# A change to a kernel

A Trainium2 kernel in raw Bass. Each change is traced through the code before it is run; then its result is given, and at the end why.

## The inputs

From the reference program:

~~~python
D_MODEL = 1024
BATCH = 1
SEQ = 512
DEPTH = 2
DEC_BATCH = 8
DEC_SEQ = 8
PAST_LEN = 2048
PAGE_SIZE = 128
N_A = DEPTH // 2
N_B = DEPTH - N_A
MEM_W = D_MODEL // 4
H_MEM = 4
MEM_HD = MEM_W // H_MEM
N_MEM = 256
RET_HD = 128
H_RET = (D_MODEL - MEM_W) // RET_HD
RET_W = H_RET * RET_HD
RET_CHUNK = 128
V_HD = 128
H_MLA = (D_MODEL - MEM_W) // V_HD
MLA_W = H_MLA * V_HD
Q_LORA = 384
KV_LORA = 256
NOPE = 128
ROPE = 64
Q_BLOCK = 128
D_FF = 4 * D_MODEL
ROPE_BASE = 10000.0
EPS = 1e-6
kernel_name = 'yoco_retention_mla_memory_decoder_step'
F32 = jnp.float32
~~~

The reference program's inputs, by name, type and shape:

~~~text
x_prompt: float32 [1, 512, 1024]
x_sample: float32 [8, 8, 1024]
mem_prompt: float32 [1, 256, 1024]
state_ret: float32 [1, 8, 6, 128, 128]
cache_mla: float32 [160, 128, 320]
cache_mem_k: float32 [2, 8, 256, 4, 64]
cache_mem_v: float32 [2, 8, 256, 4, 64]
page_table: int32 [8, 16]
a_norm1: float32 [1, 1024]
a_w_in: float32 [1, 1024, 3328]
a_w_out: float32 [1, 1024, 1024]
b_norm1: float32 [1, 1024]
b_w_in: float32 [1, 1024, 640]
b_q_norm: float32 [1, 384]
b_w_qb: float32 [1, 384, 1152]
b_w_out: float32 [1, 1024, 1024]
kv_norm: float32 [1024]
w_dkv: float32 [1024, 320]
kv_a_norm: float32 [256]
w_uk: float32 [6, 256, 128]
w_uv: float32 [6, 256, 128]
mem_norm: float32 [2, 1024]
w_mem_k: float32 [2, 1024, 256]
w_mem_v: float32 [2, 1024, 256]
mlp_norm: float32 [2, 1024]
w_up: float32 [2, 1024, 4096]
w_down: float32 [2, 4096, 1024]
final_norm: float32 [1024]
~~~

## The kernel

This version passes the check below. Parts that the changes do not touch are left out, as marked.

~~~python
from contextlib import ExitStack
import numpy as np
import concourse.bass as bass
from concourse import mybir
F32 = mybir.dt.float32
F32R = mybir.dt.float32r
I32 = mybir.dt.int32
ALU = mybir.AluOpType
ACT = mybir.ActivationFunctionType
AX = mybir.AxisListType.X
P = 128
D = 1024
KD = D // P
SEQ, NB, TS = 512, 8, 8
NS = NB * TS
ROWS = SEQ + NS
HALF = ROWS // 2
RT = SEQ // P
DEPTH = 2
H_MEM, MEM_HD, NMEM, MEM_W = 4, 64, 256, 256
H_RET, RET_W = 6, 768
H_MLA, Q_LORA, KV, NOPE, ROPE = 6, 384, 256, 128, 64
# ... lines 23 to 25 left out
NPAGES = PAST // PAGE
EPS = 1e-6
MLA_SCALE = float(NOPE + ROPE) ** -0.5
MEM_SCALE = float(MEM_HD) ** -0.5
# ... lines 30 to 38 left out
M_MEM = 0
M_Z = M_MEM + 4 * DEPTH
M_OUT = [0, 0]
M_MLP = [0, 0]
M_OUT[0] = M_Z + 2 + 4 * H_RET
# ... lines 44 to 47 left out
M_OUT[1] = M_QB + H_MLA + H_MLA // 2
# ... lines 49 to 52 left out
LAP = 2 * GROUP
G_A1, G_MEM, G_MLP, G_KVN, G_B1, G_FIN, G_BQ, G_KVA = 0, 8, 24, 40, 48, 56, 64, 67
N_GAIN = 69
BASE = 16512
TILE = ROWS * 4
ACTS = KD * TILE
A_RES = BASE
A_XH = A_RES + ACTS
A_XL = A_XH + ACTS
A_MH = A_XL + ACTS
A_ML = A_MH + ACTS
# ... lines 64 to 66 left out
A_KT = A_WL + NSPLIT * KD * P * 4
A_MROW = A_KT + DEPTH * 2 * NMEM * 4
A_IDENT = A_MROW + DEPTH * 2 * 512 * 4
A_ONES = A_IDENT + 512
A_GAIN = A_ONES + 512
A_VEC = A_GAIN + 288
A_RSTD = A_VEC + 256
A_SS = A_RSTD + TILE
# ... lines 75 to 80 left out
class Count:
    def __init__(self, sem):
        self.sem, self.n, self.lap, self.i, self.at = sem, 0, 0, None, 0
    def enter(self, i, lap):
        self.i, self.lap, self.at = i, lap, self.n
    def leave(self, laps):
        assert self.n - self.at == self.lap, (self.n - self.at, self.lap)
        self.n, self.i = self.at + laps * self.lap, None
    def value(self):
        return self.n if self.i is None else self.i * self.lap + self.n
def at(pos, i, lap=LAP):
    return pos if i is None else i * lap + pos
def halves(ap):
    return ap.rearrange("p (a b) -> p a b", a=2)
def build(nc, t, o):
    with ExitStack() as ctx:
        def sb(name, shape, dtype, where):
            size = int(np.prod(shape[1:])) * 4
            assert where >= BASE and where % 32 == 0 and where + size <= SB_END, (name, where, size)
            return nc.alloc_sbuf_tensor_at(name, shape, dtype, offset=where)
        def sem(name):
            return ctx.enter_context(nc.semaphore(name))
        res = sb("res", [P, KD, ROWS], F32, A_RES)
        xh = sb("xh", [P, KD, ROWS], F32R, A_XH)
        xl = sb("xl", [P, KD, ROWS], F32R, A_XL)
        mh = sb("mh", [P, KD, ROWS], F32R, A_MH)
        ml = sb("ml", [P, KD, ROWS], F32R, A_ML)
# ... lines 108 to 111 left out
        mrow = sb("mrow", [P, DEPTH, 2, 2 * MEM_W], F32, A_MROW)
        ident = sb("ident", [P, P], F32, A_IDENT)
        ones = sb("ones", [P, P], F32, A_ONES)
        gain = sb("gain", [P, N_GAIN], F32, A_GAIN)
        rstd = sb("rstd", [P, ROWS], F32, A_RSTD)
        ss = sb("ss", [P, ROWS], F32, A_SS)
        sq = sb("sq", [P, ROWS], F32, A_SQ)
        t1 = sb("t1", [P, ROWS], F32, A_T1)
        t2 = sb("t2", [P, ROWS], F32, A_T2)
        qm = sb("qm", [P, 2, ROWS], F32, A_QM)
        def area(start):
            where = [start]
            def take(name, shape, dtype=F32):
                w = where[0]
                where[0] += (int(np.prod(shape[1:])) * 4 + 31) // 32 * 32
# ... lines 127 to 133 stand in the diff
        takeA = area(A_FREE)
        ropeC = takeA("ropeC", [P, ROWS])
        ropeS = takeA("ropeS", [P, ROWS])
        maskA = takeA("maskA", [P, H_RET, P])
# ... lines 138 to 158 left out
        memT = sb("memT", [P, KD, NMEM], F32, z0)
# ... lines 160 to 172 left out
        for layer in range(DEPTH):
# ... lines 174 to 199 left out
        uv = sb("uv", [P, 2, H_MLA, P], F32, A_KT)
        CH = 8 * CKR * 4
        pages = [sb(f"pages{n}", [P, 2, 4, CKR], F32, (A_RAW + n * CH) if n < 2 else (A_XH + (n - 2) * CH)) for n in range(6)]
        cTs = [sb(f"cTs{n}", [P, 2, 3, CHUNK], F32, (A_ML, A_RAW + 2 * CH)[n]) for n in range(2)]
        S = sb("S", [P, PAST + NEW], F32, A_XH + 4 * CH)
        sPT = sb("sPT", [P, NPAGES, P], F32, A_RSTD)
# ... lines 206 to 219 stand in the diff
        dve_own, act_own, pool_own = sem("dve_own"), sem("act_own"), sem("pool_own")
        xT_ready = sem("xT_ready")
        xT_taken = sem("xT_taken")
        x_hi, x_lo = sem("x_hi"), sem("x_lo")
        sq_ready, sq_used = sem("sq_ready"), sem("sq_used")
# ... lines 225 to 233 stand in the diff
        ms_kc = [sem(f"ms_kc{n}") for n in range(4)]
        ms_vc = [sem(f"ms_vc{n}") for n in range(4)]
        ms_q, ms_tr, ms_kT = sem("ms_q"), sem("ms_tr"), sem("ms_kT")
        ms_sc, ms_max, ms_exp, ms_ptr, ms_pt, ms_pv, ms_o, ms_otr, ms_hi, ms_lo = (
            sem(f"ms_{n}") for n in ("sc", "max", "exp", "ptr", "pt", "pv", "o", "otr", "hi", "lo"))
        s0_in = sem("s0_in")
        s_out = sem("s_out")
        r_rows, r_act, r_dve, r_kv, r_os, r_state, r_o, r_osb = (
            sem(f"r_{n}") for n in ("rows", "act", "dve", "kv", "os", "state", "o", "osb"))
        r_cent, r_sq, r_var, r_std, r_mix, r_hi, r_lo = (
            sem(f"r_{n}") for n in ("cent", "sq", "var", "std", "mix", "hi", "lo"))
        b_in, uk_in, uk_tr, uk_T = sem("b_in"), sem("uk_in"), sem("uk_tr"), sem("uk_T")
        c_done = sem("c_done")
        c_tr, c_row = sem("c_tr"), sem("c_row")
        qa_hi, qa_lo, qr_ready = sem("qa_hi"), sem("qa_lo"), sem("qr_ready")
        ab_ps, ab_taken = sem("ab_ps"), sem("ab_taken")
# ... lines 250 to 260 stand in the diff
            return w[0:k * P, col:col + P].rearrange("(k p) n -> p k n", p=P)
        @block.sync
        def _(sp):
            def load(m, src, i=None, k=KD):
# ... lines 265 to 270 stand in the diff
                        load(M_MEM + 4 * layer + 2 * which + j, wcols(w[layer], P * j))
            wa = t["a_w_in"][0]
            for j in range(2):
                load(M_Z + j, wcols(wa, 4 * RET_W + P * j))
# ... lines 275 to 277 left out
            def out_and_mlp(layer, w_out):
                for j in range(KD):
                    load(M_OUT[layer] + j, wcols(w_out, P * j))
                m0 = M_MLP[layer]
                up, down = t["w_up"][layer], t["w_down"][layer]
                with sp.Fori(0, NGROUP) as i:
                    for j in range(GROUP):
                        load(m0 + j, up[:, bass.ds(i * (GROUP * P) + j * P, P)].rearrange("(k p) n -> p k n", p=P), i)
                    for j in range(KD):
                        load(m0 + GROUP + j, down[bass.ds(i * (GROUP * P), GROUP * P), P * j:P * j + P].rearrange("(k p) n -> p k n", p=P), i)
# ... lines 288 to 291 left out
            sp.wait_ge(wlo_ready, m - NRAW + 1)
            kr_w = t["w_dkv"][:, KV:CKR].rearrange("(k p) n -> p k n", p=P)
            for n in range(2):
                sp.dma_start(raw[:, m % NRAW, :, 64 * n:64 * n + 64], kr_w).then_inc(w_loaded[m % NRAW], 16)
# ... lines 296 to 300 left out
            for j in range(H_MLA // 2):
                m = M_QB + H_MLA + j
                sp.wait_ge(wlo_ready, m - NRAW + 1)
                for n in range(2):
                    c = (NOPE + ROPE) * (2 * j + n) + NOPE
                    sp.dma_start(raw[:, m % NRAW, 0:3, 64 * n:64 * n + 64],
# ... lines 307 to 312 stand in the diff
        for m in range(M_END):
            total[m % NRAW] += 32 if m in double else 16
            loaded_value[m] = total[m % NRAW]
        def k_tiles(m):
            return 3 if M_QB <= m < M_OUT[1] else KD
        @block.gpsimd
        def _(pool):
# ... lines 320 to 331 stand in the diff
                d = dst[:, :] if len(dst.shape) == 2 else dst[:, :, :]
                pool.dma_start(d, src).then_inc(consts_in, 16)
# ... lines 334 to 353 left out
            pool.wait_ge(kv_rows, 8)
# ... lines 355 to 368 left out
            pool.wait_ge(s_out, 32 * H_RET)
            pool.wait_ge(r_lo, H_RET)
# ... lines 371 to 373 left out
            pool.wait_ge(acc_ready, M_QB)
# ... lines 375 to 383 left out
            for c in range(2):
                pool.dma_start(uv[:, c, :, :], t["w_uv"][:, P * c:P * c + P, :].rearrange("h p n -> p h n")).then_inc(uv_in, 16)
            pool.wait_ge(table_in, 16)
            pool.wait_ge(acc_ready, M_OUT[1])
            for n in range(16):
# ... lines 389 to 427 stand in the diff
                pe.wait_ge(sq_used, squares)
# ... lines 429 to 438 stand in the diff
                    for kk in range(2):
                        for r in range(2):
                            last = pe.transpose(ps[:, b, 256 * kk + P * r:256 * kk + P * r + P],
                                                memrow[:, r, P * (2 * n + kk):P * (2 * n + kk) + P], ident[:, :])
                elif n < 4 + KD:
                    for r in range(RT):
                        last = pe.transpose(ps[:, b, P * r:P * r + P], xrow[:, r, P * (n - 4):P * (n - 4) + P], ident[:, :])
                else:
                    for kk in range(KD):
# ... lines 448 to 453 stand in the diff
                for j in range(4):
# ... lines 455 to 462 stand in the diff
                for r in range(2):
# ... lines 464 to 472 stand in the diff
                if k == 0:
                    pe.wait_ge(acc_free, M_OUT[layer])
# ... lines 475 to 506 left out
            def mem_samples(layer, side):
                mb, bank = mem[layer], 4
                kc, vc, kcT, qb = mb["kc"], mb["vc"], mb["kcT"], mb["qblk"]
                def keys(b):
# ... lines 511 to 513 left out
                    elif layer == 0:
                        pe.wait_ge(std_ready, 2)
                        pe.wait_ge(kv_rows, 8)
# ... lines 517 to 555 left out
                G = 2 * layer
# ... lines 557 to 579 left out
            def ret_rows(h):
                zq, zk, zv = (z[:, h % 2, x, :] for x in range(3))
                pe.wait_ge(acc_free, M_Z + 2 + 4 * h + 3)
# ... lines 583 to 625 left out
            for h in range(1, H_RET):
                for part in range(4):
                    z_tile(h, part)
                    (ret_rows, ret_kv, ret_out, ret_var)[part](h - 1)
            last_head = (ret_rows, ret_kv, ret_out, ret_var)
            for k in range(12):
# ... lines 632 to 642 stand in the diff
                m0, h0 = M_MLP[layer], GROUP * NGROUP * layer
                def group(i, base):
                    for j in range(GROUP):
                        dense(m0 + base + j, tiles(xh), tiles(xl), i=i, k=KD,
                              ready=(x_lo, lambda kk: x0 + kk + 1) if j == 0 else None)
                    for j in range(KD):
                        dense(m0 + base + GROUP + j, tiles(mh), tiles(ml), i=i, k=KD,
# ... lines 650 to 656 stand in the diff
            stats(34)
            for j in range(5):
                dense(M_BIN + j, tiles(mh), tiles(ml), ready=(mem_lo, lambda kk: 16 + kk + 1) if j == 0 else None)
# ... lines 660 to 665 left out
            def turn(n):
# ... lines 667 to 672 left out
                if n <= RT:
                    rows = P if n < RT else NS
                    for c in range(2):
                        pe.transpose(ps[0:rows, bank, P * c:P * c + P], cT[:, c, P * n:P * n + rows], ident[:, :])
                    pe.transpose(ps[0:rows, bank, 2 * P:2 * P + 64], krT[0:64, P * n:P * n + rows], ident[0:64, 0:64]).then_inc(c_tr, 1)
# ... lines 678 to 701 left out
            def p_scores(n):
# ... lines 703 to 705 left out
                if n >= 3:
                    pe.wait_ge(p_exp, n - 2)
# ... lines 708 to 713 left out
            def p_values(i):
                pe.wait_ge(p_pt, H_MLA * (i + 1))
# ... lines 716 to 724 left out
            for n in range(UNITS_P):
# ... lines 726 to 728 left out
                if n >= 2:
                    pe.wait_ge(p_pt, n - 1)
# ... lines 731 to 737 left out
            pe.wait_ge(l_q, 1)
            def l_transposes(n, bb):
# ... lines 740 to 742 left out
                if x >= 2:
                    pe.wait_ge(l_evA, x - 1)
                    pe.wait_ge(l_evB, x - 1)
                s = 3 * (x % 2)
                pg = pages[n % 6]
# ... lines 748 to 752 left out
            def l_scores(n):
                pair = n // 4
                pe.wait_ge(l_evA, 2 * n + 2)
                pe.wait_ge(l_evB, 2 * n + 2)
                if n >= 2:
                    pe.wait_ge(l_S, n - 1)
                if pair and n % 4 == 0:
                    pe.wait_ge(l_newS, pair)
                if pair and n % 4 == 1:
                    pe.wait_ge(l_ol, pair)
# ... lines 763 to 769 left out
            def l_back(pair):
                pe.wait_ge(l_o, pair + 1)
# ... lines 772 to 777 left out
            for pair in range(4):
# ... lines 779 to 788 left out
                pe.wait_ge(l_S, 4 * pair + 3)
# ... lines 790 to 802 left out
                pe.wait_ge(l_evA, sets)
                pe.wait_ge(l_evB, sets)
                pe.wait_ge(l_exp, pair + 1)
# ... lines 806 to 809 left out
                pe.transpose(ps[0:NEW, 5, 0:P], S[:, PAST:PAST + NEW], ident[:, :]).then_inc(l_ptr, 1)
                pe.wait_ge(l_S, 4 * pair + 4)
                for kt in range(NPAGES):
                    if kt % 4 == 0:
# ... lines 814 to 821 stand in the diff
                              start=False, stop=True)
                last.then_inc(l_pv, 1)
            l_back(3)
            pe.wait_ge(l_ol, 4)
            pe.wait_ge(uv_in, 32)
            for h in range(H_MLA):
                if h >= 2:
# ... lines 829 to 848 stand in the diff
            own = Count(act_own)
            def do(ins, count=own):
                ins.then_inc(count.sem, 1)
                count.n += 1
# ... lines 853 to 859 stand in the diff
                if m >= 2 or i is not None:
                    act.wait_ge(acc_ready, at(m - 1, i))
                k = k_tiles(m)
                do(f(wh[:, m % 2, 0:k, :], raw[:, m % NRAW, 0:k, :], ACT.Copy), C[whi_ready])
            def squares(src, n=ROWS):
                if C[sq_ready].n:
                    act.wait_ge(sq_used, C[sq_ready].n)
                do(f(sq[:, 0:n], src, ACT.Square), C[sq_ready])
            def root(nth, width, out, n=HALF):
                act.wait_ge(ss_ps, nth)
                if n == HALF:
                    do(f(halves(out), ps[:, 4:6, 0:HALF], ACT.Sqrt, bias=EPS, scale=1.0 / width), C[std_ready])
                else:
# ... lines 873 to 899 stand in the diff
                    act.wait_ge(me_max, u0 + k + 1)
                    v = 16 * (k % 2)
                    if k >= 2:
                        act.wait_ge(me_tr, u0 + k - 1)
                    for b in range(2):
                        do(f(mb["E"][:, k % 2, b, :], ps[:, k % 2, 256 * b:256 * b + 256], ACT.Exp,
                             bias=vec[:, v + 4 + b:v + 5 + b], scale=MEM_SCALE, accum_out=vec[:, v + 8 + b:v + 9 + b]),
# ... lines 907 to 917 left out
            def mem_samples(layer, side):
# ... lines 919 to 926 left out
                def heads(G):
                    g = G % 2
                    act.wait_ge(ms_otr, G + 1)
                    for a in range(2):
                        for j in range(2):
                            src = ps[64 * a:64 * a + 64, 7, P * j:P * j + P].rearrange("p (b h t) -> p b h t", b=4, h=H_MEM)[:, :, 2 * j + a, :]
                            dst = mh[64 * a:64 * a + 64, 6 + j, SEQ + 32 * g:SEQ + 32 * g + 32].rearrange("p (b t) -> p b t", b=4)
                            do(f(dst, src, ACT.Copy), C[ms_hi])
                G = 2 * layer
# ... lines 936 to 966 left out
            def z_tile(h, part):
                m = M_Z + 2 + 4 * h + part
                w_head(m + 1)
                if part == 3:
                    act.wait_ge(acc_free, m + 1)
# ... lines 972 to 982 left out
            def out_and_mlp(layer, g_next):
                for j in range(KD):
                    w_head(M_OUT[layer] + j + 1)
                    act.wait_ge(acc_free, M_OUT[layer] + j + 1)
                    squares(res[:, j, :])
                    head(xh[:, j, :], res[:, j, :], G_MLP + 8 * layer + j, C[x_hi])
                root((3, 7)[layer], D, rstd[:, :])
                m0 = M_MLP[layer]
                def group(base, i=None):
                    last = i is None
                    for j in range(GROUP):
                        w_head(m0 + base + j + 1, i)
                        act.wait_ge(acc_free, at(m0 + base + j + 1, i))
                        do(f(t2[:, :], t1[:, :], ACT.Square))
                        do(f(mh[:, j, :], t2[:, :], ACT.Copy), C[h_hi])
                    for j in range(KD):
                        m = m0 + base + GROUP + j
                        if m + 1 < M_END:
                            w_head(m + 1, i)
                        if last:
                            act.wait_ge(acc_free, m + 1)
# ... lines 1004 to 1009 stand in the diff
                    group(0, i)
                for c in (own, C[whi_ready], C[h_hi]):
                    c.leave(NGROUP - 1)
                group(LAP * (NGROUP - 1))
# ... lines 1014 to 1018 left out
            for m in range(M_KV, M_QB):
                w_head(m + 1)
                act.wait_ge(acc_free, m + 1)
# ... lines 1022 to 1033 left out
            def p_exponentials(n):
                if n >= RT * H_MLA:
                    return
                keys, v = P * (n // H_MLA + 1), 16 * (n % 3)
                act.wait_ge(p_max, n + 1)
                if n >= 3:
                    act.wait_ge(p_tr, n - 2)
                do(f(mE[:, n % 3, 0:keys], ps[:, n % 3, 0:keys], ACT.Exp, bias=vec[:, v + 1:v + 2], scale=MLA_SCALE,
                     accum_out=vec[:, v + 2:v + 3]), C[p_exp])
            p_exponentials(0)
# ... lines 1044 to 1054 stand in the diff
                if n >= 2:
                    act.wait_ge(l_sc, n - 1)
                s = 3 * (x % 2)
                do(f(cTs[n % 2][:, bb, 0, :], ps[:, s, :], ACT.Copy))
# ... lines 1059 to 1061 left out
            for pair in range(4):
# ... lines 1063 to 1074 left out
                    l_ev(4 * pair + 4, 1)
                act.wait_ge(l_max, pair + 1)
                do(f(S[:, :], S[:, :], ACT.Exp, bias=vec[:, 33:34], scale=MLA_SCALE, accum_out=vec[:, 34:35]), C[l_exp])
# ... lines 1078 to 1090 stand in the diff
            def do(ins, count=own):
# ... lines 1092 to 1101 stand in the diff
                k = k_tiles(m)
                do(tt(wl[:, m % 2, 0:k, :], raw[:, m % NRAW, 0:k, :], wh[:, m % 2, 0:k, :].bitcast(F32), ALU.subtract), C[wlo_ready])
            def tail(dst, src, g, hi, count):
                do(stt(dst, src, gain[:, g:g + 1], hi.bitcast(F32), ALU.mult, ALU.subtract), count)
            def add_squares(first, n=ROWS):
                dve.wait_ge(sq_ready, C[sq_used].n + 1)
                if first is None:
                    do(tt(ss[:, 0:n], ss[:, 0:n], sq[:, 0:n], ALU.add), C[sq_used])
                else:
                    if first:
                        dve.wait_ge(ss_ps, first)
                    do(copy(ss[:, 0:n], sq[:, 0:n]), C[sq_used])
            def invert(nth, out):
                dve.wait_ge(std_ready, nth)
                do(dve.reciprocal(out, out))
# ... lines 1117 to 1151 stand in the diff
                w_tail(M_Z + j + 1)
                scaled(M_Z + j, qm[:, j, :], rstd[:, :])
            def mem_queries(layer):
# ... lines 1155 to 1181 left out
            def mem_samples(layer, side):
# ... lines 1183 to 1206 left out
                G = 2 * layer
# ... lines 1208 to 1244 left out
            def ret_kv(h):
# ... lines 1246 to 1251 left out
                for half in range(2):
                    part = s0[:, 4 * half:4 * half + 4, :]
# ... lines 1254 to 1264 left out
            def z_tile(h, part):
                m = M_Z + 2 + 4 * h + part
                w_tail(m + 1)
                dst = z[:, h % 2, part, :]
                if part < 2:
                    dve.wait_ge(acc_ready, m + 1)
# ... lines 1271 to 1291 left out
            def add_residual(m, j, i=None):
                dve.wait_ge(acc_ready, at(m + 1, i))
                do(tt(halves(res[:, j, :]), halves(res[:, j, :]), acc(m), ALU.add), C[acc_free])
            def out_and_mlp(layer, g_next):
                for j in range(KD):
# ... lines 1297 to 1299 left out
                    dve.wait_ge(x_hi, C[x_lo].n + 1)
# ... lines 1301 to 1303 left out
                def group(base, i=None):
                    last = i is None
                    for j in range(GROUP):
                        m = m0 + base + j
                        w_tail(m + 1, i)
                        dve.wait_ge(acc_ready, at(m + 1, i))
                        do(stt(halves(t1[:, :]), acc(m), 0.0, halves(rstd[:, :]), ALU.max, ALU.mult), C[acc_free])
                        dve.wait_ge(h_hi, at(h0 + base // 2 + j + 1, i, GROUP))
                        do(tt(ml[:, j, :], t2[:, :], mh[:, j, :].bitcast(F32), ALU.subtract), C[h_lo])
                    for j in range(KD):
# ... lines 1314 to 1317 left out
                        if last:
                            add_squares((3, 7)[layer] if j == 0 else None)
                            if g_next is not None:
                                dve.wait_ge(x_hi, C[x_lo].n + 1)
# ... lines 1322 to 1330 left out
            for kk in range(KD):
                if kk == 1:
                    invert(4, rstd[:, :])
                dve.wait_ge(mem_hi, 16 + kk + 1)
                tail(ml[:, kk, :], res[:, kk, :], G_B1 + kk, mh[:, kk, :], C[mem_lo])
            def rotary(m, out, r, signal):
                dve.wait_ge(acc_ready, m + 1)
# ... lines 1338 to 1375 left out
            for k in range(12):
                mem_step(1, k)
                if k <= RT:
                    rows = P if k < RT else NS
# ... lines 1380 to 1397 left out
            def p_maxima(n):
                if n >= RT * H_MLA:
                    return
                i, v = n // H_MLA, 16 * (n % 3)
                dve.wait_ge(p_sc, n + 1)
                last = ps[:, n % 3, P * i:P * i + P]
                do(tt(last, last, diag[:, :], ALU.add))
                do(dve.reduce_max(vec[:, v:v + 1], ps[:, n % 3, 0:P * (i + 1)], AX))
                do(ts(vec[:, v + 1:v + 2], vec[:, v:v + 1], -MLA_SCALE, None, ALU.mult), C[p_max])
            def p_outputs(i):
                dve.wait_ge(p_pv, i + 1)
                for c, h0, nh, bank, col in P_PARTS:
                    do(copy(ql[:, c, h0:h0 + nh, P * i:P * i + P], ps[:, bank, col:col + P * nh].rearrange("p (h r) -> p h r", r=P)),
                       C[p_o] if (c, h0, nh, bank, col) == P_PARTS[-1] else own)
            p_maxima(0)
# ... lines 1413 to 1423 stand in the diff
            def l_ev(n, bb):
                x = 2 * n + bb
# ... lines 1426 to 1431 left out
            for pair in range(4):
# ... lines 1433 to 1439 left out
                dve.wait_ge(l_S, 4 * pair + 4)
# ... lines 1441 to 1445 left out
                dve.wait_ge(l_exp, pair + 1)
# ... lines 1447 to 1452 left out
                dve.wait_ge(l_pv, pair + 1)
                do(ts(sO[:, :], ps[:, 7, 0:KV], vec[:, 35:36], None, ALU.mult), C[l_o])
                dve.wait_ge(l_otr, pair + 1)
                for bb in range(2):
                    b = 2 * pair + bb
                    for c in range(2):
                        do(copy(ql[:, c, :, SEQ + TS * b:SEQ + TS * b + TS],
                                ps[:, 7, 256 + P * c + 64 * bb:256 + P * c + 64 * bb + H_MLA * TS].rearrange("p (h t) -> p h t", t=TS)),
                           C[l_ol] if bb and c else own)
# ... lines 1462 to 1476 stand in the diff
        pos = np.concatenate([np.arange(SEQ), np.tile(PAST + np.arange(TS), NB)]).astype(f)
        inv = (f(10000.0) ** (-np.arange(half, dtype=f) / f(half))).astype(f)
# ... lines 1479 to 1528 left out
~~~

## The check

Each version is built for the chip and then run in the instruction-level simulator with its race detector on. The run must end, and the outputs must be finite and agree with the reference within bounds. A version can fail by a data race, a semaphore race, a deadlock, NaN or inf, wrong values, a read of memory that it has not written, or a refusal by the build. The simulator fills memory that was never written with NaN and refuses most reads of bytes that still belong to an earlier tile. The race detector takes semaphore waits and drains, with what follows from them, as order. Queue order serves between TensorE's matmuls and transposes, except in the row-tile case below; on another engine it does not order a compute instruction's write after an earlier compute instruction's read, whatever the distance. It also counts as data races, when nothing orders them, two engines on one PSUM bank and 32-partition quadrant, reads included; two matmuls from different row tiles of one tiling mode into one bank and quadrant; and two Pool instructions in which different Q7 cores both read or both write the same 16 partitions, the cores being counted from each operand's start partition. A wait on an engine's compute instruction covers its earlier compute instructions. Most reads of SBUF or PSUM bytes last written under another tensor's name are refused, padding included.

## Change 1, to the kernel above

~~~diff
--- before.py
+++ after.py
@@ -127,7 +127,7 @@
                 return sb(name, shape, dtype, w)
             take.where = where
             return take
-        take = area(A_MH)
+        take = area(A_XH)
         xrow = take("xrow", [P, RT, D])
         xsrow = take("xsrow", [NS, D])
         memrow = take("memrow", [P, 2, D])
@@ -206,14 +206,14 @@
         sPTn = sb("sPTn", [NEW, P], F32, A_RSTD + NPAGES * P * 4)
         sO = sb("sO", [P, KV], F32, A_QM)
         table = sb("table", [1, NB * NPAGES], I32, A_QM + 2 * TILE - 512)
-        ytmp = sb("ytmp", [P, KD, ROWS], F32, A_MH)
-        yrow = [sb(f"yrow{n}", [P, D], F32, A_XH + n * D * 4) for n in range(RT + 1)]
+        ytmp = sb("ytmp", [P, KD, ROWS], F32, A_XH)
+        yrow = [sb(f"yrow{n}", [P, D], F32, A_MH + n * D * 4) for n in range(RT + 1)]
         vec = sb("vec", [P, 64], F32, A_VEC)
         ps = ctx.enter_context(nc.psum_tensor("ps", [P, 8, 512], F32))
         def acc(m, n=HALF):
             return ps[:, 2 * (m % 2):2 * (m % 2) + 2, 0:n]
         consts_in = sem("consts_in")
-        x_in = sem("x_in")
+        mem_in, x_in, gain_in = sem("mem_in"), sem("x_in"), sem("gain_in")
         w_loaded = [sem(f"w_loaded{s}") for s in range(NRAW)]
         whi_ready, wlo_ready = sem("whi_ready"), sem("wlo_ready")
         acc_ready, acc_free = sem("acc_ready"), sem("acc_free")
@@ -225,9 +225,8 @@
         h_hi, h_lo = sem("h_hi"), sem("h_lo")
         ss_ps, std_ready = sem("ss_ps"), sem("std_ready")
         mem_hi, mem_lo = sem("mem_hi"), sem("mem_lo")
-        kv_tile = sem("kv_tile")
         kv_rows_ps, kv_rows = sem("kv_rows_ps"), sem("kv_rows")
-        out_dma = sem("out_dma")
+        out_dma, y_out = sem("out_dma"), sem("y_out")
         gate_tanh = sem("gate_tanh")
         me_sc, me_max, me_exp, me_norm = sem("me_sc"), sem("me_max"), sem("me_exp"), sem("me_norm")
         me_tr, me_pt, me_pv, me_hi, me_lo = sem("me_tr"), sem("me_pt"), sem("me_pv"), sem("me_hi"), sem("me_lo")
@@ -250,11 +249,12 @@
         p_sc, p_max, p_exp, p_norm, p_tr, p_pt, p_pv, p_o = (
             sem(f"p_{n}") for n in ("sc", "max", "exp", "norm", "tr", "pt", "pv", "o"))
         pg_in = [sem(f"pg_in{n}") for n in range(6)]
+        l_pg = sem("l_pg")
         uv_in, table_in = sem("uv_in"), sem("table_in")
         l_q, l_tr, l_evA, l_evB, l_sc, l_S, l_new, l_newS, l_max, l_exp, l_ptr, l_pt, l_pv, l_o, l_otr, l_ol = (
             sem(f"l_{n}") for n in ("q", "tr", "evA", "evB", "sc", "S", "new", "newS", "max", "exp", "ptr", "pt", "pv", "o", "otr", "ol"))
         uv_ps, uv_hi, uv_lo = sem("uv_ps"), sem("uv_hi"), sem("uv_lo")
-        y_ready, y_tr, y_row_act, y_row_dve = sem("y_ready"), sem("y_tr"), sem("y_row_act"), sem("y_row_dve")
+        y_ready, y_rms, y_inv, y_tr, y_row_act, y_row_dve = sem("y_ready"), sem("y_rms"), sem("y_inv"), sem("y_tr"), sem("y_row_act"), sem("y_row_dve")
         block = ctx.enter_context(nc.Block())
         n_out = [0]
         def wcols(w, col, k=KD):
@@ -265,6 +265,9 @@
                 if m >= NRAW or i is not None:
                     sp.wait_ge(wlo_ready, at(m - NRAW + 1, i))
                 sp.dma_start(raw[:, m % NRAW, 0:k, :], src).then_inc(w_loaded[m % NRAW], 16)
+            sp.dma_start(ident[:, :], t["c_ident"]).then_inc(mem_in, 16)
+            for n in range(2):
+                sp.dma_start(memrow[:, n, :], t["mem_prompt"][0, P * n:P * n + P, :]).then_inc(mem_in, 16)
             for layer in range(DEPTH):
                 for which, w in enumerate((t["w_mem_k"], t["w_mem_v"])):
                     for j in range(2):
@@ -307,6 +310,12 @@
                                  wq[:, c:c + 64].rearrange("(k p) n -> p k n", p=P)).then_inc(w_loaded[m % NRAW], 16)
             sp.wait_ge(l_pv, 4)
             out_and_mlp(1, t["b_w_out"][0])
+            for n in range(RT + 1):
+                sp.wait_ge(y_row_dve, n + 1)
+                sp.wait_ge(y_row_act, n + 1)
+                dst = o["y_p"][0, P * n:P * n + P, :] if n < RT else o["y_s"].rearrange("b t d -> (b t) d")
+                sp.dma_start(dst, yrow[n][0:P if n < RT else NS, :]).then_inc(y_out, 16)
+            sp.wait_ge(y_out, 16 * (RT + 1))
         loaded_value = {}
         double = {M_KV + 2} | {M_QB + H_MLA + j for j in range(H_MLA // 2)}
         total = [0] * NRAW
@@ -320,12 +329,10 @@
             def put(dst, src):
                 pool.dma_start(dst, src).then_inc(out_dma, 16)
                 n_out[0] += 1
-            for n in range(2):
-                pool.dma_start(memrow[:, n, :], t["mem_prompt"][0, P * n:P * n + P, :]).then_inc(x_in, 16)
-            for n in range(RT):
-                pool.dma_start(xrow[:, n, :], t["x_prompt"][0, P * n:P * n + P, :]).then_inc(x_in, 16)
-            pool.dma_start(xsrow[:, :], t["x_sample"].rearrange("b t d -> (b t) d")).then_inc(x_in, 16)
-            for dst, name in ((ident, "c_ident"), (gain, "gains"), (ones, "c_ones"), (ropeC, "c_ropeC"), (ropeS, "c_ropeS"),
+            pool.dma_start(gain[:, :], t["gains"]).then_inc(gain_in, 16)
+            pool.dma_start(ones[:, :], t["c_ones"]).then_inc(gain_in, 16)
+            pool.wait_ge(xT_ready, 4)
+            for dst, name in ((ropeC, "c_ropeC"), (ropeS, "c_ropeS"),
                               (qdec, "c_qdec"), (kdec, "c_kdec"), (blkq, "c_blkq"), (blkv, "c_blkv"),
                               (maskA, "c_maskA"), (maskS, "c_maskS"), (cent, "c_cent")):
                 src = t[name]
@@ -389,39 +396,35 @@
                 if n == 2:
                     pool.wait_ge(p_o, 4)
                 if n >= 6:
-                    pool.wait_ge(l_pv, (n - 6) // 4 + 1)
+                    pool.wait_ge(l_pg, n - 5)
                 for bb in range(2):
                     for g in range(4):
                         e = (2 * (n // 4) + bb) * NPAGES + 4 * (n % 4) + g
                         page = pool.value_load(table[0:1, e:e + 1], min_val=0, max_val=t["cache_mla"].shape[0] - 1)
                         pool.dma_start(pages[n % 6][:, bb, g, :],
                                        t["cache_mla"][bass.ds(page, 1), :, :].rearrange("a p n -> p (a n)")).then_inc(pg_in[n % 6], 16)
-            for n in range(RT + 1):
-                pool.wait_ge(y_row_dve, n + 1)
-                pool.wait_ge(y_row_act, n + 1)
-                if n < RT:
-                    put(o["y_p"][0, P * n:P * n + P, :], yrow[n][:, :])
-                else:
-                    put(o["y_s"].rearrange("b t d -> (b t) d"), yrow[n][0:NS, :])
             pool.wait_ge(out_dma, 16 * n_out[0])
         @block.tensor
         def _(pe):
             mm = pe.matmul
-            def dense(m, hi, lo, n=HALF, i=None, ready=None, k=None):
-                pe.wait_ge(wlo_ready, at(m + 1, i))
-                if m >= 2 or i is not None:
-                    pe.wait_ge(acc_free, at(m - 1, i))
+            def dense(m, hi, lo, n=HALF, i=None, ready=None, k=None, part=None):
                 k = k or k_tiles(m)
+                part = part or range(k)
+                if 0 in part:
+                    pe.wait_ge(wlo_ready, at(m + 1, i))
+                    if m >= 2 or i is not None:
+                        pe.wait_ge(acc_free, at(m - 1, i))
                 s = m % NSPLIT
                 cols = (0,) if n != HALF else (0, HALF)
-                for kk in range(k):
+                for kk in part:
                     if ready is not None:
                         pe.wait_ge(ready[0], ready[1](kk))
                     for nth, (w, x) in enumerate(((wh, hi), (wh, lo), (wl, hi))):
                         for c, col in enumerate(cols):
                             last = mm(ps[:, 2 * (m % 2) + c, 0:n], w[:, s, kk, :], x(kk, col, n),
                                       start=(kk == 0 and nth == 0), stop=(kk == k - 1 and nth == 2))
-                last.then_inc(acc_ready, 1)
+                if k - 1 in part:
+                    last.then_inc(acc_ready, 1)
             def tiles(a):
                 return lambda kk, col, n: a[:, kk, col:col + n]
             def stats(squares):
@@ -429,10 +432,11 @@
                 for c in range(2):
                     last = mm(ps[:, 4 + c, 0:HALF], ones[:, :], ss[:, HALF * c:HALF * c + HALF], start=True, stop=True)
                 last.then_inc(ss_ps, 1)
-            pe.wait_ge(consts_in, 16 * 12)
-            pe.wait_ge(x_in, 16 * 7)
+            pe.wait_ge(mem_in, 16 * 3)
             for n in range(4 + KD + 1):
                 b = n % 8
+                if n == 4:
+                    pe.wait_ge(x_in, 16 * (RT + 1))
                 if n >= 8:
                     pe.wait_ge(xT_taken, n - 7)
                 if n < 4:
@@ -448,6 +452,7 @@
                         last = pe.transpose(ps[:, b, NS * kk:NS * kk + NS], xsrow[:, P * kk:P * kk + P], ident[0:NS, 0:NS])
                 last.then_inc(xT_ready, 1)
             pe.wait_ge(xT_taken, 4 + KD + 1)
+            pe.wait_ge(gain_in, 16 * 2)
             pe.wait_ge(sq_used, KD)
             mm(ps[:, 4, 0:NMEM], ones[:, :], ss[:, 0:NMEM], start=True, stop=True).then_inc(ss_ps, 1)
             for layer in range(DEPTH):
@@ -455,8 +460,7 @@
                     dense(M_MEM + 4 * layer + j, lambda kk, col, n: mh[:, kk, NMEM * layer:NMEM * layer + n],
                           lambda kk, col, n: ml[:, kk, NMEM * layer:NMEM * layer + n], n=NMEM,
                           ready=(mem_lo, lambda kk: 8 * layer + kk + 1))
-            for m in range(8):
-                pe.wait_ge(kv_tile, 1)
+            def kv_to_rows(m):
                 if m >= 2:
                     pe.wait_ge(kv_rows, m - 1)
                 src = kT[:, m // 4, m % 2, :] if m % 4 < 2 else vT[:, 2 * (m // 4) + m % 2, :]
@@ -464,9 +468,10 @@
                     last = pe.transpose(ps[:, 6 + m % 2, P * r:P * r + P], src[:, P * r:P * r + P], ident[:, :])
                 last.then_inc(kv_rows_ps, 1)
             stats(2 * KD)
-            xrdy = (x_lo, lambda kk: kk + 1)
-            dense(M_Z, tiles(xh), tiles(xl), ready=xrdy)
-            dense(M_Z + 1, tiles(xh), tiles(xl))
+            for j in range(2):
+                dense(M_Z + j, tiles(xh), tiles(xl), ready=(x_lo, lambda kk: kk + 1) if j == 0 else None)
+                for m in range(4 * j, 4 * j + 4):
+                    kv_to_rows(m)
             UNITS = 2 * RT
             def mem_step(layer, k):
                 mb, u0 = mem[layer], UNITS * layer
@@ -632,11 +637,14 @@
                 mem_step(0, k)
                 if k % 3 == 2:
                     last_head[k // 3](H_RET - 1)
-            def out_and_mlp(layer, ready, value):
-                pe.wait_ge(ready, value)
+            def out_and_mlp(layer, ready):
                 pe.wait_ge(me_lo, RT * (layer + 1))
                 pe.wait_ge(ms_lo, 2 * (layer + 1))
-                for j in range(KD):
+                heads = (ready, lambda kk: min(kk + 1, H_RET))
+                for part in (range(H_RET - 1), range(H_RET - 1, KD)):
+                    for j in range(2):
+                        dense(M_OUT[layer] + j, tiles(mh), tiles(ml), ready=heads, part=part)
+                for j in range(2, KD):
                     dense(M_OUT[layer] + j, tiles(mh), tiles(ml))
                 x0 = (8, 24)[layer]
                 stats((24, 45)[layer])
@@ -650,7 +658,7 @@
                               ready=(h_lo, lambda kk: at(h0 + base // 2 + kk + 1, i, GROUP)) if j == 0 else None)
                 with pe.Fori(0, NGROUP) as i:
                     group(i, 0)
-            out_and_mlp(0, r_lo, H_RET)
+            out_and_mlp(0, r_lo)
             stats(32)
             for j in range(3):
                 dense(M_KV + j, tiles(xh), tiles(xl), ready=(x_lo, lambda kk: 16 + kk + 1) if j == 0 else None)
@@ -814,8 +822,10 @@
                         pe.wait_ge(l_pt, 5 * pair + kt // 4 + 1)
                     pg = pages[(4 * pair + kt // 4) % 6]
                     for bb in range(2):
-                        mm(ps[64 * bb:64 * bb + 64, 7, 0:KV], sPT[:, kt, 64 * bb:64 * bb + 64], pg[:, bb, kt % 4, 0:KV],
-                           start=(kt == 0), stop=False)
+                        last = mm(ps[64 * bb:64 * bb + 64, 7, 0:KV], sPT[:, kt, 64 * bb:64 * bb + 64], pg[:, bb, kt % 4, 0:KV],
+                                  start=(kt == 0), stop=False)
+                    if kt % 4 == 3:
+                        last.then_inc(l_pg, 1)
                 pe.wait_ge(l_pt, 5 * pair + 5)
                 for bb in range(2):
                     last = mm(ps[64 * bb:64 * bb + 64, 7, 0:KV], sPTn[:, 64 * bb:64 * bb + 64], crow[0:NS, RT, 0:KV],
@@ -829,20 +839,24 @@
                     pe.wait_ge(uv_lo, h - 1)
                 for half in range(2):
                     for c in range(2):
-                        last = mm(ps[:, 2 * (h % 2) + half, 0:HALF], uv[:, c, h, :],
+                        last = mm(ps[:, 4 + 2 * (h % 2) + half, 0:HALF], uv[:, c, h, :],
                                   ql[:, c, h, HALF * half:HALF * half + HALF], start=(c == 0), stop=(c == 1))
                 last.then_inc(uv_ps, 1)
-            out_and_mlp(1, uv_lo, H_MLA)
-            stats(53)
+            out_and_mlp(1, uv_lo)
+            pe.wait_ge(sq_used, 53)
+            for r in range(RT + 1):
+                rows = P if r < RT else NS
+                last = mm(ps[0:rows, 7, 64 * r:64 * r + 64], ss[:, P * r:P * r + rows], ones[:, 0:64], start=True, stop=True)
+            last.then_inc(ss_ps, 1)
             pe.wait_ge(acc_free, M_END)
             pe.wait_ge(y_ready, KD)
             for n in range(2 * (RT + 1)):
                 r, g = n // 2, n % 2
                 rows = P if r < RT else NS
-                if n >= 4:
-                    pe.wait_ge((y_row_dve, y_row_act)[g], r - 1)
+                if n >= 7:
+                    pe.wait_ge((y_row_dve, y_row_act)[(n - 7) % 2], (n - 7) // 2 + 1)
                 for j in range(4):
-                    last = pe.transpose(ps[0:rows, n % 4, P * j:P * j + P], ytmp[:, 4 * g + j, P * r:P * r + rows], ident[:, :])
+                    last = pe.transpose(ps[0:rows, n % 7, P * j:P * j + P], ytmp[:, 4 * g + j, P * r:P * r + rows], ident[:, :])
                 last.then_inc(y_tr, 1)
         @block.scalar
         def _(act):
@@ -853,7 +867,7 @@
                 act.wait_ge(count.sem, count.value())
             C = {s: Count(s) for s in (whi_ready, x_hi, sq_ready, h_hi, std_ready, mem_hi, kv_rows, gate_tanh, me_exp, me_pt,
                                        me_hi, ms_exp, ms_pt, ms_hi, r_act, r_os, r_osb, r_sq, r_std, r_hi, qa_hi,
-                                       p_exp, p_pt, l_evA, l_S, l_exp, uv_hi, y_row_act)}
+                                       p_exp, p_pt, l_evA, l_S, l_exp, uv_hi, y_ready, y_rms, y_row_act)}
             f = act.activation
             def w_head(m, i=None):
                 act.wait_ge(w_loaded[m % NRAW], at(loaded_value[m], i, 16 * LAP // NRAW))
@@ -873,27 +887,30 @@
                     do(f(out, ps[:, 4, 0:n], ACT.Sqrt, bias=EPS, scale=1.0 / width), C[std_ready])
             def head(dst, src, g, count):
                 do(f(dst, src, ACT.Copy, scale=gain[:, g:g + 1]), count)
-            w_head(0)
+            for n in range(RT):
+                act.dma_start(xrow[:, n, :], t["x_prompt"][0, P * n:P * n + P, :]).then_inc(x_in, 16)
+            act.dma_start(xsrow[:, :], t["x_sample"].rearrange("b t d -> (b t) d")).then_inc(x_in, 16)
+            act.wait_ge(gain_in, 16 * 2)
             for kk in range(KD):
                 act.wait_ge(xT_taken, kk // 2 + 1)
                 squares(memT[:, kk, :], NMEM)
+                head(mh[:, kk, 0:NMEM], memT[:, kk, :], G_MEM + kk, C[mem_hi])
+            w_head(0)
+            root(1, D, rstd[:, 0:NMEM], NMEM)
+            for kk in range(KD):
+                head(mh[:, kk, NMEM:2 * NMEM], memT[:, kk, :], G_MEM + KD + kk, C[mem_hi])
             act.wait_ge(xT_taken, 4 + KD + 1)
-            for layer in range(DEPTH):
-                for kk in range(KD):
-                    head(mh[:, kk, NMEM * layer:NMEM * layer + NMEM], memT[:, kk, :], G_MEM + 8 * layer + kk, C[mem_hi])
-                if layer == 0:
-                    root(1, D, rstd[:, 0:NMEM], NMEM)
             for m in range(M_MEM, M_Z):
                 w_head(m + 1)
                 squares(res[:, m, :])
                 head(xh[:, m, :], res[:, m, :], G_A1 + m, C[x_hi])
-            for m in range(M_Z):
-                act.wait_ge(kv_rows_ps, m + 1)
-                col = MEM_W * (m % 4 // 2) + P * (m % 2)
-                do(f(mrow[:, m // 4, :, col:col + P], ps[:, 6 + m % 2, 0:2 * P].rearrange("p (r d) -> p r d", r=2), ACT.Copy), C[kv_rows])
             root(2, D, rstd[:, :])
-            w_head(M_Z + 1)
-            w_head(M_Z + 2)
+            for j in range(2):
+                w_head(M_Z + j + 1)
+                for m in range(4 * j, 4 * j + 4):
+                    act.wait_ge(kv_rows_ps, m + 1)
+                    col = MEM_W * (m % 4 // 2) + P * (m % 2)
+                    do(f(mrow[:, m // 4, :, col:col + P], ps[:, 6 + m % 2, 0:2 * P].rearrange("p (r d) -> p r d", r=2), ACT.Copy), C[kv_rows])
             def mem_step(layer, k):
                 mb, u0 = mem[layer], 2 * RT * layer
                 if k < 2 * RT:
@@ -1004,6 +1021,8 @@
                             squares(res[:, j, :])
                             if g_next is not None:
                                 head(xh[:, j, :], res[:, j, :], g_next + j, C[x_hi])
+                            else:
+                                do(f(ytmp[:, j, :], res[:, j, :], ACT.Copy, scale=gain[:, G_FIN + j:G_FIN + j + 1]), C[y_ready])
                 with act.Fori(0, NGROUP - 1) as i:
                     for c, lap in ((own, GROUP), (C[whi_ready], LAP), (C[h_hi], GROUP)):
                         c.enter(i, lap)
@@ -1044,11 +1063,11 @@
             p_exponentials(1)
             for n in range(RT * H_MLA):
                 i, h = n // H_MLA, n % H_MLA
-                p_exponentials(n + 2)
                 act.wait_ge(p_tr, n + 1)
                 if h == 0 and i >= 2:
                     act.wait_ge(p_pv, i - 1)
                 do(f(mPT[:, i % 2, 0:i + 1, h, :], ps[:, 3 + n % 2, 0:P * (i + 1)].rearrange("p (j r) -> p j r", r=P), ACT.Copy), C[p_pt])
+                p_exponentials(n + 2)
             def l_ev(n, bb):
                 x = 2 * n + bb
                 act.wait_ge(l_tr, x + 1)
@@ -1078,13 +1097,16 @@
             w_head(M_OUT[1])
             for h in range(H_MLA):
                 act.wait_ge(uv_ps, h + 1)
-                do(f(halves(mh[:, h, :]), ps[:, 2 * (h % 2):2 * (h % 2) + 2, 0:HALF], ACT.Copy), C[uv_hi])
+                do(f(halves(mh[:, h, :]), ps[:, 4 + 2 * (h % 2):6 + 2 * (h % 2), 0:HALF], ACT.Copy), C[uv_hi])
             out_and_mlp(1, None)
-            root(8, D, rstd[:, :])
+            act.wait_ge(ss_ps, 8)
+            do(f(vec[:, 48:48 + RT], ps[:, 7, 0:64 * RT:64], ACT.Sqrt, bias=EPS, scale=1.0 / D))
+            do(f(vec[0:NS, 48 + RT:49 + RT], ps[0:NS, 7, 64 * RT:64 * RT + 1], ACT.Sqrt, bias=EPS, scale=1.0 / D), C[y_rms])
+            act.wait_ge(y_inv, 1)
             for r in range(RT + 1):
                 rows = P if r < RT else NS
                 act.wait_ge(y_tr, 2 * r + 2)
-                do(f(yrow[r][0:rows, 512:D], ps[0:rows, (2 * r + 1) % 4, :], ACT.Copy), C[y_row_act])
+                do(f(yrow[r][0:rows, 512:D], ps[0:rows, (2 * r + 1) % 7, :], ACT.Copy, scale=vec[0:rows, 56 + r:57 + r]), C[y_row_act])
         @block.vector
         def _(dve):
             own = Count(dve_own)
@@ -1092,10 +1114,10 @@
                 ins.then_inc(count.sem, 1)
                 count.n += 1
                 dve.wait_ge(count.sem, count.value())
-            C = {s: Count(s) for s in (wlo_ready, acc_free, xT_taken, sq_used, mem_lo, x_lo, kv_tile, h_lo,
+            C = {s: Count(s) for s in (wlo_ready, acc_free, xT_taken, sq_used, mem_lo, x_lo, h_lo,
                                        me_max, me_norm, me_lo, ms_q, ms_kT, ms_max, ms_o, ms_lo, r_dve, r_state, r_mix, r_lo,
                                        c_done, c_row, qa_lo, qr_ready, uk_T, ab_taken, p_max, p_norm, p_o,
-                                       l_q, l_evB, l_newS, l_max, l_pt, l_o, l_ol, uv_lo, y_ready, y_row_dve)}
+                                       l_q, l_evB, l_newS, l_max, l_pt, l_o, l_ol, uv_lo, y_inv, y_row_dve)}
             tt, stt, ts, copy = dve.tensor_tensor, dve.scalar_tensor_tensor, dve.tensor_scalar, dve.tensor_copy
             def w_tail(m, i=None):
                 dve.wait_ge(whi_ready, at(m + 1, i))
@@ -1117,35 +1139,39 @@
             def scaled(m, out, r, count=None):
                 dve.wait_ge(acc_ready, m + 1)
                 do(tt(halves(out), acc(m), halves(r), ALU.mult), C[acc_free])
-            for n in range(4 + KD + 1):
+            for n in range(4):
                 dve.wait_ge(xT_ready, n + 1)
-                if n < 4:
-                    do(copy(memT[:, 2 * n:2 * n + 2, :], ps[:, n % 8, :].rearrange("p (k r) -> p k r", k=2)), C[xT_taken])
-                elif n < 4 + KD:
+                do(copy(memT[:, 2 * n:2 * n + 2, :], ps[:, n, :].rearrange("p (k r) -> p k r", k=2)), C[xT_taken])
+            def memory_tail(layer, kk):
+                dve.wait_ge(mem_hi, KD * layer + kk + 1)
+                c = NMEM * layer
+                tail(ml[:, kk, c:c + NMEM], memT[:, kk, :], G_MEM + 8 * layer + kk, mh[:, kk, c:c + NMEM], C[mem_lo])
+            dve.wait_ge(gain_in, 16 * 2)
+            for kk in range(KD):
+                add_squares(None if kk else 0, NMEM)
+                memory_tail(0, kk)
+            for n in range(4, 4 + KD + 1):
+                dve.wait_ge(xT_ready, n + 1)
+                if n < 4 + KD:
                     do(copy(res[:, n - 4, 0:SEQ], ps[:, n % 8, :]), C[xT_taken])
                 else:
                     do(copy(res[:, :, SEQ:ROWS], ps[:, n % 8, :].rearrange("p (k r) -> p k r", k=KD)), C[xT_taken])
-                if n == 4 + KD:
+                if n == 5:
                     w_tail(0)
-                if 4 <= n < 4 + KD:
-                    add_squares(0 if n == 4 else None, NMEM)
-            for layer in range(DEPTH):
-                for kk in range(KD):
-                    dve.wait_ge(mem_hi, 8 * layer + kk + 1)
-                    c = NMEM * layer
-                    tail(ml[:, kk, c:c + NMEM], memT[:, kk, :], G_MEM + 8 * layer + kk, mh[:, kk, c:c + NMEM], C[mem_lo])
-                if layer == 0:
-                    invert(1, rstd[:, 0:NMEM])
+            invert(1, rstd[:, 0:NMEM])
             for m in range(M_MEM, M_Z):
                 w_tail(m + 1)
+                if m < 4:
+                    memory_tail(1, 2 * m)
+                    memory_tail(1, 2 * m + 1)
                 dve.wait_ge(acc_ready, m + 1)
                 dst = kT[:, m // 4, m % 2, :] if m % 4 < 2 else vT[:, 2 * (m // 4) + m % 2, :]
                 do(tt(dst, ps[:, 2 * (m % 2), 0:NMEM], rstd[:, 0:NMEM], ALU.mult), C[acc_free])
                 add_squares(1 if m == 0 else None)
                 dve.wait_ge(x_hi, m + 1)
                 tail(xl[:, m, :], res[:, m, :], G_A1 + m, xh[:, m, :], C[x_lo])
-            do(dve.memset(t1[:, 0:1], 0.0), C[kv_tile])
             invert(2, rstd[:, :])
+            dve.wait_ge(consts_in, 16 * 9)
             do(tt(ropeC[:, :], ropeC[:, :], rstd[:, :], ALU.mult))
             do(tt(ropeS[:, :], ropeS[:, :], rstd[:, :], ALU.mult))
             for j in range(2):
@@ -1413,11 +1439,11 @@
             p_maxima(1)
             for n in range(RT * H_MLA):
                 i, v = n // H_MLA, 16 * (n % 3)
-                p_maxima(n + 2)
                 dve.wait_ge(p_exp, n + 1)
                 do(dve.reciprocal(vec[:, v + 3:v + 4], vec[:, v + 2:v + 3]))
                 e = mE[:, n % 3, 0:P * (i + 1)]
                 do(ts(e, e, vec[:, v + 3:v + 4], None, ALU.mult), C[p_norm])
+                p_maxima(n + 2)
                 if i and n % H_MLA == 2:
                     p_outputs(i - 1)
             p_outputs(RT - 1)
@@ -1462,15 +1488,15 @@
             w_tail(M_OUT[1])
             for h in range(H_MLA):
                 dve.wait_ge(uv_hi, h + 1)
-                do(tt(halves(ml[:, h, :]), ps[:, 2 * (h % 2):2 * (h % 2) + 2, 0:HALF], halves(mh[:, h, :].bitcast(F32)), ALU.subtract), C[uv_lo])
+                do(tt(halves(ml[:, h, :]), ps[:, 4 + 2 * (h % 2):6 + 2 * (h % 2), 0:HALF], halves(mh[:, h, :].bitcast(F32)), ALU.subtract), C[uv_lo])
             out_and_mlp(1, None)
-            invert(8, rstd[:, :])
-            for kk in range(KD):
-                do(stt(ytmp[:, kk, :], res[:, kk, :], gain[:, G_FIN + kk:G_FIN + kk + 1], rstd[:, :], ALU.mult, ALU.mult), C[y_ready])
+            dve.wait_ge(y_rms, 1)
+            do(dve.reciprocal(vec[:, 56:56 + RT], vec[:, 48:48 + RT]))
+            do(dve.reciprocal(vec[0:NS, 56 + RT:57 + RT], vec[0:NS, 48 + RT:49 + RT]), C[y_inv])
             for r in range(RT + 1):
                 rows = P if r < RT else NS
                 dve.wait_ge(y_tr, 2 * r + 1)
-                do(copy(yrow[r][0:rows, 0:512], ps[0:rows, 2 * r % 4, :]), C[y_row_dve])
+                do(ts(yrow[r][0:rows, 0:512], ps[0:rows, 2 * r % 7, :], vec[0:rows, 56 + r:57 + r], None, ALU.mult), C[y_row_dve])
 def constants():
     f = np.float32
     def rope_tables(half, heads):
~~~

### Trace

1. Inventory, in diff order.
- Staging `xrow`, `xsrow`, `memrow` moves from A_MH to A_XH.
- `ytmp` moves to A_XH, `yrow` to A_MH.
- New semaphores are `mem_in`, `gain_in`, `y_out`, `l_pg`, `y_rms`, `y_inv`; `kv_tile` goes.
- SP loads `ident` and `memrow` and stores y.
- Pool loads `gain` and `ones`, waits `xT_ready` 4, then loads nine constants; page reuse waits on `l_pg`.
- PE: `dense` gains `part`; input waits are split; `kv_to_rows` interleaves with M_Z; the output projection is split at tile 5; `uv` uses banks 4-7; final sums go to bank 7; y transposes rotate over 7 banks.
- ACT: x DMAs, memory heads earlier, row copies interleaved, `ytmp` writes, later `p_exponentials`, row scaling.
- DVE: matching reorders, and reciprocals in `vec`.

2. Staging bytes. TILE is 2304 and ACTS 18432. The three tensors take 16384+4096+8192 = 28672, so they cover xh and 10240 bytes of xl. Could `head(xh...)` overwrite unread rows? ACT first passes `xT_taken` 13. DVE makes the 13th increment after `xT_ready` 13, hence after every transpose. xl follows `x_hi`. Memory heads now go to mh before that wait, and staging no longer lies there.

3. Input arrival. `mem_in` gets 3 increments of 16 and PE waits 48. `x_in` gets 4+1 and PE waits 80. `gain_in` gets 2 and PE, ACT and DVE each wait 32. All are full totals, so no partial DMA count can satisfy them. `ones` is first read by PE after `gain_in`.

4. Constants. The old total of 12 loses ident, gain and ones, leaving 9. Only DVE visibly waits for 9. Does PE read `cent` unguarded? `ret_rows` waits `acc_free` M_Z+2+4h+3, and DVE reaches that only after `consts_in` 144. ACT's head work passes the same kind of `acc_free` wait. Pool's `xT_ready` 4 needs only SP's DMAs.

5. Startup cycle. PE n=8 needs `xT_taken` 1, and n=12 needs 5. DVE copies 0..3, then for kk=0 waits `sq_ready` 1 and `mem_hi` 1, which ACT supplies after `xT_taken` 1. ACT's next square needs `sq_used` 1, from DVE's `add_squares`. At kk=7 both leave. ACT does `w_head(0)`; DVE copies n=4,5 and does `w_tail(0)`, which needs that head, then n=6..12. PE then has 13 taken and `sq_used` 8, and writes bank 4; ACT's `root(1)` feeds `invert(1)`. No cycle. Bank 4 was copied at n=4 and n=12, both inside the 13.

6. Memory tiles. DVE's m=0..3 emit layer-1 tails 2m and 2m+1 before waiting `acc_ready`. PE m=4 wants `mem_lo` 9..16 and `wlo_ready` 5, both reached in m=3. ACT's layer-1 heads come before `w_head(1)`, so nothing points backwards. Whether a Pool DMA in the omitted lines lands on `memT` during these later reads is not visible.

7. Removed `kv_tile`. What now orders kT/vT writes before `kv_to_rows`? `stats(2*KD)` waits `sq_used` 16. DVE's 16th comes at m=7, after the eighth kT/vT write. ACT then runs `w_head(M_Z+1)`, copies 0-3, `w_head(M_Z+2)` (needs `acc_ready` 9, from dense M_Z), copies 4-7. PE's order is dense M_Z, rows 0-3, dense M_Z+1, rows 4-7. DVE's `w_tail(M_Z+1)` feeds the second dense. Banks 6/7 reuse waits `kv_rows` m-1. The dropped memset of one t1 column only carried the signal.

8. Split projection. Order: j=0 kk 0-4, j=1 kk 0-4, j=0 kk 5-7, j=1 kk 5-7. Banks are 0/1 and 2/3, so each accumulation group keeps its own zero region. `acc_ready` rises in m order. Is there a cycle? Before j=0 completes, PE needs `wlo_ready` M_OUT+2. ACT's `w_head(M_OUT+1)` needs, besides its weight load, only `acc_ready` M_OUT and comes first in its loop. DVE's lines for its first loop are partly omitted; every printed neighbour puts `w_tail` before the `acc_ready` wait, and no printed line gives the other order. The remaining head's PE work is already issued.

9. Does this early dense share banks with head 5's readers? Ret steps also interleave with `z_tile`, whose dense owns banks 0-3; their exact banks are omitted. Memory scores in banks 0/1 are covered by `me_lo`. `stats` on 4/5 follows `ready` 6.

10. uv on banks 4-7. Earlier readers are covered by `l_evA`, `l_evB`, `l_S` and `l_ol` 4. h=2 reuses 4/5 after `uv_lo` 1, and DVE's tail follows ACT's copy through `uv_hi`. ACT slices 4:6 and 6:8 match PE.

11. Pages. Chunk n reuses slot n%6 from chunk n-6; `l_pg` rises once per value chunk, so chunk n-6 gives n-5. n=6 waits 1, n=15 waits 10. Transposes and scores of that chunk precede it on PE, whose matmuls complete in program order.

12. p loop. At n=0, `p_exponentials(2)` now follows the copy of unit 0, with exps 0,1 out. Norm 0 needs only `p_exp` 1, transposes need norm 0, and `p_scores(3)` needs `p_exp` 1. At n=12 the copy waits `p_pv` 1, which needs units 0-5. For vec slots, maxima n+2 reuses n-1's columns after `p_exp` n+1. No wait depends on a later increment.

13. Final sums. `ss` as stationary gives rows of per-token sums; columns 64r, r=0..4, fill 320 of bank 7. Each start clears has_written bits without clearing data, per the Trainium skill's PSUM page, and nothing accumulates later. ACT reads 0:256:64 and 256. `y_rms` orders DVE's reciprocals and `y_inv` orders ACT. Columns 48-52 and 56-60 fit in 64.

14. `ytmp` over xh: ACT writes tile 0 after `acc_free` of the first down tile, behind all up matmuls. It holds res·gain; multiplying transposed rows by 1/rms gives the same formula. yrow takes 20480 bytes across mh and 2048 bytes of ml; writes follow `y_tr`, behind the last dense.

15. Bank rotation. n=7 reuses 0 after DVE 1; n=8 reuses 1 after ACT 1; n=9 reuses 2 after DVE 2. Readers 2r%7 and (2r+1)%7 agree for r=4: banks 1 and 2. Bank 7 is never written by transposes. SP waits both halves before each store, and finally `y_out` 80.

16. Weighing. No fault follows from the printed lines. The riskiest access is PE's early dense before the last head finishes; its data is closed by `ready` with `min(kk + 1, H_RET)` and its banks by the acc_free and `me_lo` waits. Residual doubt is in omitted DVE and Pool lines. The forecast is a pass.

Verdict before the run: it passes the check (chance of passing: 82 in 100).

### Result

The version passed the check.

## Why change 1 passed

A near version failed with a data race:

~~~text
PsumBankConflict: PSUM bank conflict (core 0): Activation READ(ps) and the earlier PE WRITE(ps) both use PSUM bank 2, partitions 0-31, and nothing orders them: the earlier instruction is PE instruction #7043 and engine Activation is only synchronized with PE instructions through #7038.
Prior Instruction I-8101 :  PE Matmult out=[dt.float32@ps_set+1024:[[4096, 128], [1, 288]]] in=[dt.float32r@mh_52_set:[[4608, 128], [1, 288]], dt.float32r@wl_56_set+1024:[[2048, 128], [1, 128]]] start_tensor_calc=False stop_tensor_calc=False tile_size=(128, 128) tile_position=(0, 0) 
[cut]
~~~

From that version to this one:

~~~diff
--- before.py
+++ after.py
@@ -227,5 +227,5 @@
         mem_hi, mem_lo = sem("mem_hi"), sem("mem_lo")
         kv_rows_ps, kv_rows = sem("kv_rows_ps"), sem("kv_rows")
-        out_dma = sem("out_dma")
+        out_dma, y_out = sem("out_dma"), sem("y_out")
         gate_tanh = sem("gate_tanh")
         me_sc, me_max, me_exp, me_norm = sem("me_sc"), sem("me_max"), sem("me_exp"), sem("me_norm")
@@ -315,6 +315,6 @@
                 sp.wait_ge(y_row_act, n + 1)
                 dst = o["y_p"][0, P * n:P * n + P, :] if n < RT else o["y_s"].rearrange("b t d -> (b t) d")
-                sp.dma_start(dst, yrow[n][0:P if n < RT else NS, :]).then_inc(out_dma, 16)
-                n_out[0] += 1
+                sp.dma_start(dst, yrow[n][0:P if n < RT else NS, :]).then_inc(y_out, 16)
+            sp.wait_ge(y_out, 16 * (RT + 1))
         loaded_value = {}
         double = {M_KV + 2} | {M_QB + H_MLA + j for j in range(H_MLA // 2)}
@@ -840,5 +840,5 @@
                 for half in range(2):
                     for c in range(2):
-                        last = mm(ps[:, 2 * (h % 2) + half, 0:HALF], uv[:, c, h, :],
+                        last = mm(ps[:, 4 + 2 * (h % 2) + half, 0:HALF], uv[:, c, h, :],
                                   ql[:, c, h, HALF * half:HALF * half + HALF], start=(c == 0), stop=(c == 1))
                 last.then_inc(uv_ps, 1)
@@ -1098,5 +1098,5 @@
             for h in range(H_MLA):
                 act.wait_ge(uv_ps, h + 1)
-                do(f(halves(mh[:, h, :]), ps[:, 2 * (h % 2):2 * (h % 2) + 2, 0:HALF], ACT.Copy), C[uv_hi])
+                do(f(halves(mh[:, h, :]), ps[:, 4 + 2 * (h % 2):6 + 2 * (h % 2), 0:HALF], ACT.Copy), C[uv_hi])
             out_and_mlp(1, None)
             act.wait_ge(ss_ps, 8)
@@ -1489,5 +1489,5 @@
             for h in range(H_MLA):
                 dve.wait_ge(uv_hi, h + 1)
-                do(tt(halves(ml[:, h, :]), ps[:, 2 * (h % 2):2 * (h % 2) + 2, 0:HALF], halves(mh[:, h, :].bitcast(F32)), ALU.subtract), C[uv_lo])
+                do(tt(halves(ml[:, h, :]), ps[:, 4 + 2 * (h % 2):6 + 2 * (h % 2), 0:HALF], halves(mh[:, h, :].bitcast(F32)), ALU.subtract), C[uv_lo])
             out_and_mlp(1, None)
             dve.wait_ge(y_rms, 1)
~~~

The riskiest place is the layer 1 projection, which now starts before the last `uv` heads are drained. With `part=range(H_RET - 1)`, PE's tile kk=0 waits only `uv_lo` 1. The last uv matmul group, h=5, had already forced `uv_lo` 4, so heads 4 and 5 may still be awaiting their ACT and DVE reads. Those readers raise `uv_hi` and `uv_lo`, never `acc_free`. Only separate banks protect them: `ps[:, 4 + 2 * (h % 2) + half, 0:HALF]`, with ACT and DVE reading `4 + 2 * (h % 2):6 + 2 * (h % 2)`, while `dense` uses banks 0-3.

The near version kept uv on `2 * (h % 2) + half`, so h=5 sat in banks 2 and 3. Its message shows a PE write to bank 2 taking `mh` tile 0 and a `wl` slot 1 tile. #7043 is five after #7038. That fits `dense`'s fifth matmul (nth=2, first column half) after h=5's final matmul, the one `uv_ps` 6 signals. The Activation read is likely h=5's copy. The deciding rule, unordered engines on one bank and quadrant, is in the message and in the Trainium skill's PSUM page. The diff's other edits, which move the y stores from `out_dma` to `y_out`, do not touch this pair.

On a chip. No chip run of this version is shown, and a pass in the simulator leaves that open.

The trace in hindsight. The forecast was right, but the closing reason misses the main protection. Step 16 says "its banks by the acc_free and `me_lo` waits": uv readers raise neither, so in layer 1 the move to banks 4-7 protects them. Step 10 checked that move's slices and reuse without tying it to the early dense. Step 8's "Banks are 0/1 and 2/3" holds for layer 0 (M_OUT[0] = 34); in layer 1 the message's slot 1 and bank 2, five matmuls after #7038, put j=0 on 2/3 and j=1 on 0/1. Other counts hold: 28672 bytes, nine constants, `l_pg` 1 and 10, 320 columns. Steps 6, 8 and 9 rested partly on left-out Pool, DVE and retention lines; the pass settles those doubts for the simulator only.

To carry over. When a matmul group is started before its last inputs are ready, check its output banks against the pending PSUM readers of the producers it no longer waits for; a per-tile input wait does not cover later heads' readers.
